# A change to a kernel

A Trainium2 kernel in Tile. Each change is traced through the code before it is run; then its result is given, and at the end why.

## The inputs

From the reference program:

~~~python
D_MODEL = 1024
BATCH = 1
SEQ = 512
DEPTH = 2
CHUNK = 64
Q_BLOCK = 128
EPS = 1e-6
ML_HEADS = 4
ML_HD = 256
ML_W = ML_HEADS * ML_HD
ML_CONV = 4
GLA_HEADS = 4
GLA_DK = 64
GLA_DV = 128
GLA_WK = GLA_HEADS * GLA_DK
GLA_W = GLA_HEADS * GLA_DV
GLA_RANK = 16
GLA_TAU = 16.0
DSA_HEADS = 4
DSA_HD = 128
DSA_W = DSA_HEADS * DSA_HD
IDX_HEADS = 8
IDX_DIM = 64
TOPK_MAX = 256
REL_BUCKETS = 32
REL_MAX_DIST = 128
D_MIX = ML_W + GLA_W + DSA_W
COLUMN_LAYOUT = (
    ('ml_q', ML_W), ('ml_k', ML_W), ('ml_v', ML_W), ('ml_o', ML_W), ('ml_z', ML_W),
    ('ml_i', ML_HEADS), ('ml_f', ML_HEADS),
    ('gla_q', GLA_WK), ('gla_k', GLA_WK), ('gla_v', GLA_W), ('gla_a', GLA_RANK), ('gla_r', GLA_W),
    ('dsa_q', DSA_W), ('dsa_k', DSA_W), ('dsa_v', DSA_W), ('dsa_z', DSA_W),
    ('idx_q', IDX_HEADS * IDX_DIM), ('idx_k', IDX_DIM), ('idx_w', IDX_HEADS),
)
N_IN = sum(width for _, width in COLUMN_LAYOUT)
kernel_name = 'hybrid_mlstm_gla_dsa_block'
def setup_inputs(seed: int = 0) -> dict:
    key = jax.random.key(seed)
    ks = jax.random.split(key, 16)
    f32 = jnp.float32
    def nrm(k, shape, scale):
        return jax.random.normal(k, shape, f32) * scale
    x = nrm(ks[0], (BATCH, SEQ, D_MODEL), 1.0)
    norm_g = 1.0 + nrm(ks[1], (DEPTH, D_MODEL), 0.02)
    w_in = nrm(ks[2], (DEPTH, D_MODEL, N_IN), D_MODEL ** -0.5)
    ml_conv_w = nrm(ks[3], (DEPTH, ML_CONV, 2 * ML_W), ML_CONV ** -0.5)
    ml_conv_b = nrm(ks[4], (DEPTH, 2 * ML_W), 0.02)
    ml_b_i = nrm(ks[5], (DEPTH, ML_HEADS), 0.1)
    ml_b_f = jnp.linspace(3.0, 6.0, ML_HEADS, dtype=f32)[None, :] + nrm(ks[6], (DEPTH, ML_HEADS), 0.1)
    ml_norm_g = 1.0 + nrm(ks[7], (DEPTH, ML_W), 0.02)
    gla_w_a = nrm(ks[8], (DEPTH, GLA_RANK, GLA_WK), GLA_RANK ** -0.5)
    gla_b_a = nrm(ks[9], (DEPTH, GLA_WK), 0.02)
    gla_norm_g = 1.0 + nrm(ks[10], (DEPTH, GLA_W), 0.02)
    dsa_q_g = 1.0 + nrm(ks[11], (DEPTH, DSA_HD), 0.02)
    dsa_k_g = 1.0 + nrm(ks[12], (DEPTH, DSA_HD), 0.02)
    w_out = nrm(ks[13], (DEPTH, D_MIX, D_MODEL), D_MIX ** -0.5)
    rel_bias = nrm(ks[14], (REL_BUCKETS, DSA_HEADS), 0.2)
    return {'x': x, 'norm_g': norm_g, 'w_in': w_in, 'ml_conv_w': ml_conv_w, 'ml_conv_b': ml_conv_b,
            'ml_b_i': ml_b_i, 'ml_b_f': ml_b_f, 'ml_norm_g': ml_norm_g, 'gla_w_a': gla_w_a,
            'gla_b_a': gla_b_a, 'gla_norm_g': gla_norm_g, 'dsa_q_g': dsa_q_g, 'dsa_k_g': dsa_k_g,
            'w_out': w_out, 'rel_bias': rel_bias}
def setup_inputs(seed=0):
    import zlib
    import numpy as np
    out = dict(_drawn_inputs(seed))
    spreads = {}
    factors = {'ml_conv_b': 7.647,
     'ml_b_i': 64.0,
     'ml_norm_g': 4.67,
     'gla_b_a': 8.0,
     'gla_norm_g': 7.009,
     'dsa_q_g': 8.0,
     'dsa_k_g': 8.0,
     'rel_bias': 19.316}
    for name, (base, spread) in spreads.items():
        noise = np.random.default_rng([zlib.crc32(name.encode()), seed]).standard_normal(out[name].shape)
        drawn = base * np.exp(spread * noise) if base else spread * noise
        out[name] = jnp.asarray(drawn.astype(out[name].dtype))
    for name, factor in factors.items():
        out[name] = (out[name] * factor).astype(out[name].dtype)
    return out
~~~

## The kernel

This version passes the check below. Parts that the changes do not touch are left out, as marked.

~~~python
import math
from contextlib import ExitStack
import numpy as np
import concourse.bass as bass
import concourse.tile as tile
from concourse import mybir
from concourse._compat import with_exitstack
F32 = mybir.dt.float32
F32R = mybir.dt.float32r
U8 = mybir.dt.uint8
BF16 = mybir.dt.bfloat16
AF = mybir.ActivationFunctionType
OP = mybir.AluOpType
AX = mybir.AxisListType
PSUM = bass.MemoryType.PSUM
DRAM = bass.MemoryType.DRAM
S = 512
D = 1024
DEPTH = 2
NB = S // 128
KT = D // 128
EPS = 1e-6
N_IN = 9312
BUCKETS = 32
OFF = dict(ml_q=0, ml_k=1024, ml_v=2048, ml_o=3072, ml_z=4096, ml_i=5120, ml_f=5124,
# ... lines 26 to 28 left out
LEVELS = (64, 32, 16, 8, 4, 2, 1)
AHEAD_LEVELS = 3
RELW = 640
NEG_INADM = -3.0e38
NEG_TAKEN = -3.3e38
NEG_CUT = -3.2e38
NEG_MASK = -1.0e30
# ... lines 36 to 39 left out
    lev = np.zeros((128, len(LEVELS), 32), np.float32)
# ... lines 41 to 45 left out
    half, exact = BUCKETS // 2, BUCKETS // 4
# ... lines 47 to 53 left out
HALVES = (slice(0, 64), slice(64, 128))
MISC = (("idx_k", 64, 0), ("gla_a", 16, 64), ("ml_i", 4, 96), ("ml_f", 4, 100), ("idx_w", 8, 104))
PLAN = (("ml", 0), ("ml", 1), ("ml", 2), ("close", "ml_z", 0, 0), ("ml", 3), ("close", "gla_r", 0, 2), ("dsa_qk", 0),
# ... lines 57 to 59 left out
    def wide(*names):
        order.append(("wide",) + tuple(OFF[n] + 256 * g for n, g in names))
# ... lines 62 to 80 left out
PIECES = {"wide": 4, "out": 4, "in": 2, "gqk": 2, "misc": 1}
WIDTH = {"wide": 512, "out": 512, "in": 256, "gqk": 256, "misc": 128}
# ... lines 83 to 85 left out
    for layer in range(DEPTH):
        w = w_in[layer].reshape(KT, 128, N_IN).transpose(1, 0, 2)
        wo = w_out[layer]
        at = 0
# ... lines 90 to 108 left out
PAR_W = 108
TICK_PE = 1.3
TICK_K, TICK_T = 4, 2
SEMAPHORE, PIPE = 0.2, 0.13
BEHIND = {"sel": ("dve",)}
BACKLOG = {None: 11.0, "sel": 0.3}
ALONE = ("gla", "ml", "sel", "scores")
BUFFERS = {"gla": 6, "dsa": 4, "ml": 4, "mlv": 1, "conv": 2, "qk": 2, "y": 2, "scores": 4, "gates": 5}
PRIORITY = {"conv": 1, "y": -1, "norm": 0, "split": 0, "ml": 0, "mlv": 2, "scores": 0, "gla": 2, "dsa": 2, "sel": 4}
def pack_parameters(p):
    pack = np.zeros((DEPTH, 128, PAR_W), np.float32)
    for layer in range(DEPTH):
# ... lines 121 to 132 left out
def free_size(ap):
    return math.prod(ap.shape[1:])
class Meter:
    def __init__(self, engine, name, clock):
        self.engine, self.name, self.clock = engine, name, clock
    def __getattr__(self, op):
        f = getattr(self.engine, op)
        def call(*args, **kw):
            outs = [args[0]] + [v for k, v in kw.items() if k == "accum_out" and v is not None]
            ins = [v for v in args[1:] if hasattr(v, "ap")]
            ins += [v for k, v in kw.items() if k != "accum_out" and hasattr(v, "ap")]
            self.clock.book(self.name, self.cost(op, args, kw), outs, ins)
            return f(*args, **kw)
        return call
    def cost(self, op, args, kw):
# ... lines 148 to 163 left out
        n = free_size(args[1]) if op == "max" else free_size(out)
        pointers = sum(hasattr(v, "ap") and free_size(v) == 1 for v in (*args[2:], *kw.values()))
        accum = kw.get("accum_out") is not None
        if self.name == "act":
            switch = self.clock.ln != (args[2] == AF.Ln)
# ... lines 169 to 175 left out
class Clock:
    DMA, ISSUE = 3.5, 0.06
    def __init__(self):
        self.at = dict(pe=0.0, act=0.0, dve=0.0, pool=0.0, sync=0.0)
        self.now = 0.0
        self.ln = True
        self.projecting = False
        self.written, self.touched = {}, {}
        self.rings = {}
    def leave(self):
        return 0.085 * self.projecting
    def begin(self):
        self.now = self.at["pe"]
    def ring(self, tag, tile, bufs):
        ring = self.rings.setdefault(tag, [])
        ring.append(tile.name)
        if len(ring) > bufs:
            old = ring.pop(0)
            late = [t for t in self.touched.pop(old, {}).values()]
            self.written.pop(old, None)
            if late:
                t = max(late)
                self.touched.setdefault(tile.name, {})[(0, 1 << 20, 0, 1 << 20)] = t
    @staticmethod
    def box(ap):
        if ap.space == DRAM:
            return 0, 1 << 20, 0, 1 << 20
        (step, parts), free = ap.ap[0], ap.ap[1:]
        p, f = divmod(ap.offset, step)
        return p, p + parts, f, f + sum((n - 1) * s for s, n in free) + 1
    def latest(self, table, engine, ap):
        at = table.get(ap.name)
        if not at:
            return 0.0
        p0, p1, f0, f1 = self.box(ap)
        return max((t + (SEMAPHORE if e != engine else 0.0 if e == "pe" else PIPE) for (q0, q1, g0, g1), (t, e) in at.items()
                    if q0 < p1 and p0 < q1 and g0 < f1 and f0 < g1), default=0.0)
    def book(self, engine, cost, outs, ins):
        at = self.at
# ... lines 215 to 226 left out
class Background:
    def __init__(self, clock, buffers):
        self.clock, self.buffers = clock, buffers
        self.tasks = []
    def add(self, gen, kind=None, ready=0.0):
        task = {"gen": gen, "done": False, "kind": kind, "started": False, "ready": ready}
        self.tasks.append(task)
        return task
    def startable(self, task):
        if task["started"]:
            return True
        active = [t["kind"] for t in self.tasks if t["started"]]
        if task["kind"] in ALONE and task["kind"] in active:
            return False
        return sum(BUFFERS.get(k, 0) for k in active + [task["kind"]]) <= self.buffers
    def start(self, gen, kind):
        task = self.add(gen, kind)
        while not self.startable(task):
            self.stall()
        self.step(task)
        return task
    def step(self, task):
        task["started"] = True
        self.clock.begin()
        after = None
        try:
            after = next(task["gen"])
        except StopIteration:
            task["done"] = True
            self.tasks.remove(task)
        task["ready"] = self.clock.at[after] if after else self.clock.now + SEMAPHORE
    def due(self, task):
        late = BACKLOG.get(task["kind"], BACKLOG[None])
        return max(task["ready"], max(self.clock.at[e] for e in BEHIND.get(task["kind"], ("act", "dve", "pool"))) - late)
    def pick(self):
        for task in sorted(self.tasks, key=lambda t: PRIORITY.get(t["kind"], 1)):
            if self.startable(task) and self.due(task) <= self.clock.at["pe"]:
                return task
    def tick(self):
        end = self.clock.at["pe"] + TICK_PE
        task = self.pick()
        while task and self.clock.at["pe"] < end:
            self.step(task)
            task = self.pick()
    def drain(self, *tasks):
        while not all(t["done"] for t in tasks):
            self.stall()
    def stall(self):
        task = self.pick()
        if task:
            self.step(task)
        else:
            self.clock.at["pe"] = min(self.due(t) for t in self.tasks if self.startable(t))
@with_exitstack
def hybrid_kernel(ctx, tc, a, out, dbg=None):
    bass_nc = tc.nc
    clock = Clock()
    class nc:
        tensor = Meter(bass_nc.tensor, "pe", clock)
        scalar = Meter(bass_nc.scalar, "act", clock)
        vector = Meter(bass_nc.vector, "dve", clock)
        gpsimd = Meter(bass_nc.gpsimd, "pool", clock)
        sync = Meter(bass_nc.sync, "sync", clock)
    def D_(name, ap):
        if dbg and name in dbg:
            nc.gpsimd.dma_start(dbg[name], ap)
    ctx.enter_context(tc.manual_schedule())
    N_T4, N_T2 = 10, 19
    W_BUFS, RAWS, LOAD = 12, 2, 4.5
    const = ctx.enter_context(tc.tile_pool(name="const", bufs=1))
    par = ctx.enter_context(tc.tile_pool(name="par", bufs=2))
    wp = ctx.enter_context(tc.tile_pool(name="wp", bufs=2))
    wk = ctx.enter_context(tc.tile_pool(name="wk", bufs=2))
    sm = ctx.enter_context(tc.tile_pool(name="sm", bufs=8))
    dram = ctx.enter_context(tc.tile_pool(name="dram", bufs=2, space=DRAM))
    psp = ctx.enter_context(tc.tile_pool(name="psp", bufs=3, space=PSUM))
    psa = ctx.enter_context(tc.tile_pool(name="psa", bufs=5, space=PSUM))
    def pp(name):
        t = psp.tile([128, 512], F32, tag="pp", name=name)
        clock.ring("pp", t, 3)
        return t
    def pa(name):
        t = psa.tile([128, 512], F32, tag="pa", name=name)
        clock.ring("pa", t, 5)
        return t
    def t4(name, n=1024, dtype=F32):
        return wk.tile([128, 1024], dtype, tag="t4", name=name, bufs=N_T4)[:, 0:n]
    def t2(name, n=512):
        return wk.tile([128, 516], F32, tag="t2", name=name, bufs=N_T2)[:, 0:n]
    def small(name, n=8, bufs=None):
        return sm.tile([128, n], F32, tag=f"s{n}", name=name, bufs=bufs or {1: 10, 4: 8, 8: 8}[n])
    def blocks(t, b):
        return t.rearrange("p (b c) -> p b c", b=b)
    xr = const.tile([128, NB, D], F32, name="xr")
    def load_x(sb):
        nc.sync.dma_start(xr[:, sb, :], a["x"][0, 128 * sb:128 * sb + 128, :])
    load_x(0)
    ident = const.tile([128, 128], F32, name="ident")
    nc.scalar.dma_start(ident, a["c_ident"])
    mhalf = const.tile([128, 8], F32, name="mhalf")
    nc.vector.memset(mhalf, -0.5)
    warm = const.tile([128, 8], F32, name="warm")
    nc.scalar.activation(warm, mhalf, AF.Exp)
    sel0 = const.tile([128, 128], BF16, name="sel0")
    nc.gpsimd.memset(sel0, 0.0)
    nc.gpsimd.memset(sel0[0:64, 64:128], NEG_MASK)
    selt = [sel0] + [const.tile([128, 128 * (i + 1)], BF16, name=f"sel{i}") for i in range(1, NB)]
    head = const.tile([128, 2], F32, name="head")
    nc.vector.memset(head, 0.0)
    for odd, r in enumerate(HALVES):
        nc.vector.memset(head[r, odd:odd + 1], 1.0)
    xhi = const.tile([128, KT, S], F32R, name="xhi")
    xlo = const.tile([128, KT, S], F32R, name="xlo")
    qzs = [const.tile([128, 2, 64 * NB], F32, name=f"qz{i}") for i in range(2)]
    for t in qzs:
        for odd, r in enumerate(HALVES):
            nc.gpsimd.memset(t[r, 1 - odd], 0.0)
    lev = const.tile([128, len(LEVELS), 32], U8, name="lev")
    def rstd_of(ss, n, dim, rs, scale=1.0):
        nc.gpsimd.tensor_scalar(rs, ss, scale / dim, scale * EPS, op0=OP.mult, op1=OP.add)
        nc.gpsimd.tensor_tensor(rs, rs, mhalf[:, :n], op=OP.pow)
    def high_part(ps, hi, gain=None):
        if gain is None:
            nc.scalar.activation(hi, ps, AF.Copy)
        else:
            for c in range(ps.shape[1]):
                nc.scalar.activation(hi[:, c], ps[:, c], AF.Copy, scale=gain[:, c:c + 1])
    def low_part(ps, hi, lo, gain=None):
        if gain is None:
            nc.vector.tensor_sub(lo, ps, hi.bitcast(F32))
        else:
            for c in range(ps.shape[1]):
                nc.vector.scalar_tensor_tensor(lo[:, c], ps[:, c], gain[:, c:c + 1], hi[:, c].bitcast(F32),
                                               op0=OP.mult, op1=OP.subtract)
    def split_task(pieces):
        for ps, hi, _ in pieces:
            high_part(ps, hi)
        yield
        for ps, hi, lo in pieces:
            low_part(ps, hi, lo)
    class Piece:
        def __init__(self, layer, at, n):
            self.layer, self.at, self.n = layer, at, n
            self.raw = self.hi = self.parts = None
            self.loaded = 0.0
    units, to_load = [], []
    for layer in range(DEPTH):
        at = 0
        for spec in group_order():
            units.append((spec, [Piece(layer, at + i, WIDTH[spec[0]]) for i in range(PIECES[spec[0]])]))
            at += PIECES[spec[0]]
            to_load += units[-1][1]
    to_split, half_done, held, wanted = [], [], [], []
    state = {"used": 0, "raw": 0, "unit": 0}
    def w_tile(name, dtype):
        return wp.tile([128, 1024], dtype, tag="w", name=name, bufs=W_BUFS)
    def make_room(most=RAWS):
        while to_load and state["raw"] < most:
            if state["used"] + 1 > W_BUFS - (2 if any(p.hi is None for p in wanted) or not held else 0):
                break
            p = to_load.pop(0)
            state["used"] += 1
            state["raw"] += 1
            p.raw = w_tile("raw", F32)
            nc.sync.dma_start(p.raw, a["w_pack"][p.layer, p.at])
            p.loaded = clock.at["pe"] + LOAD
            to_split.append(p)
    def prepare():
        if half_done:
            p = half_done.pop()
            lo = w_tile("lo", F32R)
            nc.vector.tensor_sub(lo, p.raw, p.hi.bitcast(F32))
# ... lines 399 to 401 left out
            make_room()
        if to_split and to_split[0].loaded <= clock.at["pe"] and state["used"] + 2 <= W_BUFS:
            p = to_split.pop(0)
            state["used"] += 2
            p.hi = w_tile("hi", F32R)
            nc.scalar.activation(p.hi, p.raw, AF.Copy)
            half_done.append(p)
    def need(p):
        while p.parts is None:
            if not half_done:
                clock.at["pe"] = max(clock.at["pe"], to_split[0].loaded)
            prepare()
        return p.parts
    def take(kind, at=None):
        spec, pieces = units[state["unit"]]
        assert spec[0] == kind and (at is None or spec[1] == at), (spec, kind, at)
        state["unit"] += 1
        wanted.extend(pieces)
        held.extend(pieces)
        return pieces
    def give_back():
        p = held.pop(0)
        wanted.remove(p)
        state["used"] -= 2
        make_room()
    bg = Background(clock, N_T2 - 1)
    def tick():
        prepare()
        bg.tick()
    def mm3(ps, lh, ll, rh, rl, first, last):
        nc.tensor.matmul(ps, lhsT=lh, rhs=rh, start=first, stop=False)
        nc.tensor.matmul(ps, lhsT=lh, rhs=rl, start=False, stop=False)
        nc.tensor.matmul(ps, lhsT=ll, rhs=rh, start=False, stop=last)
    def proj_t(pieces, blk, s0=0, last=False):
        ps = pp("pt")
        c = slice(128 * blk, 128 * blk + 128)
        for k in range(KT):
            n = KT // len(pieces)
            wh, wl = need(pieces[k // n])
            mm3(ps[:, s0:S], wh[k % n][:, c], wl[k % n][:, c], xhi[:, k, s0:S], xlo[:, k, s0:S], k == 0, k == KT - 1)
            if last and k % n == n - 1:
                give_back()
            if k % TICK_T == TICK_T - 1 and k < KT - 1:
                tick()
        return ps
    def wide(pieces, f, before=None):
        pss = {}
        def part(sb, i):
            if i == 0:
                if before:
                    before(sb)
                pss[sb] = pp("pn")
            s = slice(128 * sb, 128 * sb + 128)
            wh, wl = need(pieces[i])
            for j in range(2):
                k = 2 * i + j
                mm3(pss[sb], xhi[:, k, s], xlo[:, k, s], wh[j], wl[j], k == 0, k == KT - 1)
            if sb == NB - 1:
                give_back()
            if i == 3:
                f(sb, pss.pop(sb))
            tick()
        lone = NB if before else NB - 2
        for sb in range(lone):
            for i in range(4):
                part(sb, i)
        if not before:
            for i in range(4):
                for sb in range(lone, NB):
                    part(sb, i)
    def chunks_t(pieces, f, s0=0):
        for b in range(2):
            f(b, proj_t(pieces, b, s0, b == 1))
            tick()
    def log_sigmoid(dst, z, tmp):
        nc.vector.scalar_tensor_tensor(tmp, z, -1.0, z, op0=OP.mult, op1=OP.min)
        yield
        nc.scalar.activation(tmp, tmp, AF.Exp)
        nc.scalar.activation(tmp, tmp, AF.Ln, bias=1.0)
        nc.scalar.activation(warm, mhalf, AF.Exp)
        yield
        nc.vector.scalar_tensor_tensor(dst, z, 0.0, tmp, op0=OP.min, op1=OP.subtract)
    skew = dram.tile([4, 128 * RELW], F32, name="skew", bufs=1)
    def bias_rows(h, n):
        rows = skew[h, 128:128 + 128 * (RELW - 1)].rearrange("(p r) -> p r", r=RELW - 1)
        return rows[:, 512 - n:512]
    def build_bias():
# ... lines 489 to 502 left out
        flat = dram.tile([4, RELW], F32, name="flat", bufs=1)
# ... lines 504 to 507 left out
    def load_levels():
        levf = blocks(t2("levf", 32 * len(LEVELS)), len(LEVELS))
        nc.scalar.dma_start(levf, a["c_lev"])
        nc.gpsimd.tensor_copy(lev, levf)
    def norm_in(gain, sb, square):
        xs = t4("xs")
        rs = small("rx", 1)
        if square == "act":
            nc.scalar.activation(xs, xr[:, sb, :], AF.Square, accum_out=rs)
        else:
            nc.vector.tensor_tensor_reduce(xs, xr[:, sb, :], xr[:, sb, :], 1.0, 0.0, op0=OP.mult, op1=OP.add,
                                           accum_out=rs)
        yield
        rstd_of(rs, 1, D, rs)
        yield
        nc.scalar.activation(xs, xr[:, sb, :], AF.Copy, scale=rs)
        yield
        split = []
        for half in range(2):
            ps = pa("psx")
            for j in range(4):
                k = 4 * half + j
                nc.tensor.transpose(ps[:, 128 * j:128 * j + 128], xs[:, 128 * k:128 * k + 128], ident)
            d = (slice(None), slice(4 * half, 4 * half + 4), slice(128 * sb, 128 * sb + 128))
            split.append((blocks(ps, 4), xhi[d], xlo[d], gain[:, 4 * half:4 * half + 4]))
            high_part(split[-1][0], split[-1][1], split[-1][3])
            if half:
                low_part(*split[0])
            yield "pe"
        yield
        low_part(*split[1])
    def load_parameters(layer):
        pv = par.tile([128, PAR_W], F32, name="pv")
        nc.scalar.dma_start(pv, a["par_pack"][layer])
        return pv
    params = []
    def norm_task(layer, sb, ready=0.0):
        return bg.add(norm_in(params[layer][:, 88:96], sb, "act" if sb == 1 else "dve"), "norm", ready)
    norms = []
    make_room(2)
    params.append(load_parameters(0))
    load_x(1)
    make_room(4)
    for sb in (2, 3):
        load_x(sb)
    norms = [norm_task(0, sb, (3.5, 8.5, 13.0, 14.5)[sb]) for sb in range(NB)]
    for stages, at in ((2, 5.0), (1, 6.5), (1, 0.0), (2, 0.0)):
        for _ in range(stages):
            bg.step(norms[0])
        clock.at["pe"] = max(clock.at["pe"], at)
        prepare()
    need(units[0][1][1])
    params.append(load_parameters(1))
    for layer in range(DEPTH):
        L = {}
        pv_ = params[layer]
        cw = blocks(pv_[:, 0:64], 4)
        cb, b_a, gq, b_if = pv_[:, 64:80], pv_[:, 80:82], pv_[:, 82:84], pv_[0:4, 84:86]
        wa = t2("wa", 256)
        nc.scalar.dma_start(wa[64:80], a["gla_w_a"][layer])
        nc.vector.tensor_scalar(gq[:, 0:1], gq[:, 0:1], 128.0 ** -0.5, None, op0=OP.mult)
        def y_part(yt, hns, ps, sb):
# ... lines 570 to 579 left out
                    continue
                m = rs.shape[1] // NB
                n = 256 // m
                for j in range(m):
                    c = slice(n * j, n * j + n)
                    nc.vector.scalar_tensor_tensor(d[:, c], d[:, c], rs[:, m * sb + j:m * sb + j + 1], z[:, c],
                                                   op0=OP.mult, op1=OP.mult)
            yield
            while waiting():
                yield
            if not yt:
                yt.extend([blocks(t4(n, dtype=F32R), 2) for _ in range(2)] for n in ("yhi", "ylo"))
            pt = blocks(pa("psy"), 4)
            for g, (v, _, _) in enumerate(hns):
                for c in range(2):
                    nc.tensor.transpose(pt[:, 2 * g + c], v[:, sb, 128 * c:128 * c + 128], ident)
            d = (slice(None), slice(0, 2), slice(128 * sb, 128 * sb + 128))
            for g, (_, _, gain) in enumerate(hns):
                high_part(pt[:, 2 * g:2 * g + 2], yt[0][g][d], gain)
            yield
            for g, (_, _, gain) in enumerate(hns):
                low_part(pt[:, 2 * g:2 * g + 2], yt[0][g][d], yt[1][g][d], gain)
        def y_group(name, hns, g0=0):
            yt, tasks = [], []
            def part(sb, ps):
                tasks.append(bg.start(y_part(yt, hns, ps, sb), "y"))
            wide(take("wide", OFF[name] + 256 * g0), part)
            return yt, tasks
        def w_out_part(q, yt, tasks, after=None):
            pieces = take("out", 512 * q)
            def chunk(sb, half):
                bg.drain(tasks[sb])
                s = slice(128 * sb, 128 * sb + 128)
                c = slice(512 * half, 512 * half + 512)
                ps = pp("pw")
                for k in range(4):
                    wh, wl = need(pieces[2 * half + k // 2])
                    yhi, ylo = (t[k // 2][:, k % 2, s] for t in yt)
                    mm3(ps, yhi, ylo, wh[k % 2], wl[k % 2], k == 0, k == 3)
                    if k % 2:
                        if sb == NB - 1:
                            give_back()
                        if k == 1:
                            tick()
                nc.vector.tensor_tensor(xr[:, sb, c], ps, xr[:, sb, c], op=OP.add)
                if after == "store":
                    nc.sync.dma_start(out[0, s, c], xr[:, sb, c])
                elif after == "norm" and half:
                    norms.append(norm_task(layer + 1, sb))
                tick()
            for pr in range(2):
                for half in range(2):
                    for sb in (2 * pr, 2 * pr + 1):
                        chunk(sb, half)
        def rank_weights():
            nc.gpsimd.memset(zw.bitcast(F32), 0.0)
            yield
            yield
            yield
            for at in (64, 32):
                nc.scalar.activation(zw[at:at + 16], wa[64:80], AF.Copy)
            yield
            nc.vector.tensor_sub(zw[0:16], wa[64:80], zw[64:80].bitcast(F32))
            yield
        def rank_task(zin, ps):
            for at in (64, 0):
                nc.scalar.activation(zin[at:at + 16], ps, AF.Copy)
            yield
            nc.vector.tensor_sub(zin[32:48], ps, zin[64:80].bitcast(F32))
        def gates_task(misc):
            gates = t2("gates")[0:64]
            nc.gpsimd.memset(gates, 0.0)
            li = t2("li")[0:4]
            zf = t2("zf")[0:4]
            nc.gpsimd.dma_start(li, misc[96:100, :])
            nc.gpsimd.dma_start(zf, misc[100:104, :])
            yield
            yield
            nc.vector.tensor_scalar(li, li, b_if[:, 0:1], None, op0=OP.add)
            nc.vector.tensor_scalar(zf, zf, b_if[:, 1:2], None, op0=OP.add)
            tm = t2("tm")[0:4]
            yield from log_sigmoid(zf, zf, tm)
            bc = t2("bc")[0:4]
            nc.vector.tensor_tensor_scan(bc, zf, zf, 0.0, op0=OP.add, op1=OP.bypass)
            nc.vector.tensor_sub(gates[0:4], li, bc)
            yield
            nc.vector.tensor_tensor_scan(li, gates[0:4], gates[0:4], 0.0, op0=OP.max, op1=OP.bypass)
            nc.vector.tensor_add(tm, bc, li)
            nc.vector.tensor_scalar(li, li, -1.0, None, op0=OP.mult)
            yield
            nc.scalar.activation(gates[32:36], tm, AF.Exp, scale=-1.0)
            negm = dram.tile([4, S], F32, name="negm")
            nc.sync.dma_start(negm, li)
            L["negm"] = negm
            yield
            gn = sm.tile([128, NB, 2, 4], F32, tag="gn", name="gn", bufs=1)
            ps = pa("psg")
            for i in range(NB):
                nc.tensor.transpose(ps[:, 64 * i:64 * i + 64], gates[:, 128 * i:128 * i + 128], ident[0:64, 0:64])
            nc.scalar.activation(gn, ps[:, 0:256].rearrange("p (b t c) -> p b t c", b=NB, t=2)[:, :, :, 0:4], AF.Copy)
            L["gn"] = gn
            D_("gates", gates)
            yield
        def index_weights(misc):
            yield
            iw = small("iw", 32, bufs=1)
            ps = pa("psw")
            for i in range(NB):
                nc.tensor.transpose(ps[:, 128 * i:128 * i + 128], misc[:, 128 * i:128 * i + 128], ident)
            nc.vector.tensor_scalar(blocks(iw, NB), blocks(ps, NB)[:, :, 104:112], 8.0 ** -0.5, None, op0=OP.mult)
            L["iw"] = iw
            yield
        accs = {}
        def scores(i, iqs, ikh, ikl):
            n = 128 * (i + 1)
            iw = L["iw"]
            acc = wk.tile([128, n], F32, tag=f"acc{i}", name=f"acc{i}", bufs=1)
            def add(h, rel):
                sc = iw[:, 8 * i + h:8 * i + h + 1]
                if h == 0:
                    nc.vector.tensor_scalar(acc, rel, sc, None, op0=OP.mult)
                else:
                    nc.vector.scalar_tensor_tensor(acc, rel, sc, acc, op0=OP.mult, op1=OP.add)
            pend = []
            for pair in range(4):
                pss = [pa("pss") for _ in HALVES]
                qs = [iqs[pair // 2][pair % 2][:, odd, 128 * (i - 1):128 * i] for odd in range(2)]
                for q, ps in zip(qs, pss):
                    nc.tensor.matmul(ps[:, 0:n], lhsT=q, rhs=ikh[:, 0:n], start=True, stop=False)
                for r, q, ps in zip(HALVES, qs, pss):
                    nc.tensor.matmul(ps[:, 0:n], lhsT=q[r], rhs=ikl[r, 0:n], start=False, stop=True)
                for p in pend:
                    add(*p)
                pend = []
                for odd, ps in enumerate(pss):
                    rel = t2("relu", n)
                    nc.scalar.activation(rel, ps[:, 0:n], AF.Relu, scale=0.125)
                    pend.append((2 * pair + odd, rel))
                yield
            for p in pend:
                add(*p)
            D_(f"score{i}", acc)
            nc.gpsimd.memset(acc[0:64, n - 64:n], NEG_INADM)
            accs[i] = acc
            yield
        def select(i):
            while i not in accs:
                yield
            acc = accs[i]
            n = 128 * (i + 1)
            for r in range(16):
                m8 = small("m8", 8)
                nc.vector.max(m8, acc)
                nc.vector.match_replace(acc, m8, acc, NEG_TAKEN)
                yield
            nc.vector.tensor_scalar(selt[i], acc, NEG_CUT, NEG_MASK, op0=OP.is_gt, op1=OP.mult)
        def qk_part(dst, ps, sb):
            qn = t2("qn")
            rs = small("rq", 4)
            for c in range(4):
                nc.scalar.activation(blocks(qn, 4)[:, c], blocks(ps, 4)[:, c], AF.Square, accum_out=rs[:, c:c + 1])
            nc.scalar.activation(qn, ps, AF.Copy)
            yield
            rstd_of(rs, 4, 128, rs)
            yield
            for c in range(4):
                nc.scalar.activation(blocks(qn, 4)[:, c], blocks(qn, 4)[:, c], AF.Copy, scale=rs[:, c:c + 1])
            yield
            pt = blocks(pa("psq"), 4)
            for c in range(4):
                nc.tensor.transpose(pt[:, c], qn[:, 128 * c:128 * c + 128], ident)
# ... lines 751 to 754 left out
        def gla_products(cur, qz, hs):
            n = max(32, hs)
            ps = pa("psga")[:, 0:2 * NB * n].rearrange("p (o b l) -> p o b l", o=2, b=NB)
            for blk in range(NB):
                for seg in range(1 if hs == 64 else 2):
                    s, l = 128 * blk + 64 * seg, 64 * blk + 32 * seg
                    nc.tensor.matmul(ps[64 * seg:64 * seg + 64, :, blk], lhsT=cur[:, s:s + 64], rhs=qz[:, :, l:l + n],
                                     start=True, stop=True)
            return ps.rearrange("p o b (n h) -> p (o b) n h", h=hs)
        def gla_task(p, zin, q, k, gv, hns):
# ... lines 765 to 777 left out
            def halves(t, hs):
                return t.rearrange("p (n t h) -> p n t h", t=2, h=hs)
            def differences(hs):
                dec = t2("dec")
                v, cv = halves(dec, hs), halves(cum, hs)
                ref = cv[:, :, 0, hs - 1:hs].to_broadcast([128, S // (2 * hs), hs])
                nc.gpsimd.tensor_tensor(v[:, :, 0, :], ref, cv[:, :, 0, :], op=OP.subtract)
                nc.gpsimd.tensor_tensor(v[:, :, 1, :], cv[:, :, 1, :], ref, op=OP.subtract)
                decs.append((dec, hs))
            def decays():
                dec, hs = decs.pop(0)
                nc.scalar.activation(dec, dec, AF.Exp, scale=1.0 / 16.0)
                cooked.append((dec, hs))
            def weigh():
                dec, hs = cooked[-1]
                v, kv, qv = (halves(t, hs) for t in (dec, k, q))
                nc.vector.tensor_tensor(v[:, :, 0, :], v[:, :, 0, :], kv[:, :, 0, :], op=OP.mult)
                qz = qzs[LEVELS.index(hs) % 2]
                for odd, r in enumerate(HALVES):
                    nc.vector.tensor_tensor(qz[r, odd].rearrange("p (n h) -> p n h", h=hs), v[r, :, 1, :], qv[r, :, 1, :],
                                            op=OP.mult)
            kd = za
            c4 = blocks(cum, NB)
            el = small("el", NB)
            nc.scalar.activation(el, c4[:, :, 127], AF.Exp, scale=1.0 / 16.0)
            nc.gpsimd.tensor_tensor(blocks(kd, NB), c4[:, :, 127:128].to_broadcast([128, NB, 128]), c4, op=OP.subtract)
            differences(LEVELS[0])
            yield
            nc.scalar.activation(kd, kd, AF.Exp, scale=1.0 / 16.0)
            decays()
            differences(LEVELS[1])
            yield
            nc.vector.tensor_mul(kd, kd, k)
# ... lines 811 to 819 left out
            nc.scalar.activation(kdn, pt[:, 0:128 * m], AF.Copy)
            st = blocks(t2("st", 128 * m), m)
            yield
            ps = blocks(pa("psst"), NB)
            for blk in range(m):
                for hh, r in enumerate(HALVES):
                    nc.tensor.matmul(ps[r, blk], lhsT=kdn[:, 128 * blk + 64 * hh:128 * blk + 64 * hh + 64],
                                     rhs=gv[:, blk, 128 * hh:128 * hh + 128], start=True, stop=True)
            for blk in range(m):
                if blk == 0:
                    nc.vector.tensor_copy(st[:, 0], ps[:, 0])
                else:
                    nc.vector.scalar_tensor_tensor(st[:, blk], st[:, blk - 1], el[:, blk:blk + 1], ps[:, blk],
                                                   op0=OP.mult, op1=OP.add)
            att = blocks(t4("att"), 2 * NB)
            nc.gpsimd.memset(att[64:128, :, 0:64], 0.0)
            yield
# ... lines 837 to 867 left out
            rs = sm.tile([128, 2 * NB], F32, tag=f"rg{p}", name="rg", bufs=1)
# ... lines 869 to 953 left out
        def ml_products(h, qT, kT, convs, got, before):
# ... lines 955 to 960 left out
            def weights(j):
                sw = t2("sw", S - 128 * j)
                nc.scalar.activation(sw, nm[:, 128 * j:S], AF.Exp, bias=gn[:, j, 0, h:h + 1])
                return sw
            def causal(sw):
                nc.gpsimd.affine_select(sw[:, 0:128], sw[:, 0:128], pattern=[[1, 128]], compare_op=OP.is_ge,
                                        fill=0.0, base=0, channel_multiplier=-1)
# ... lines 968 to 974 left out
            for j in range(NB):
# ... lines 976 to 987 left out
                hi, lo = (wk.tile([128, n], F32R, tag=f"sw{x}{j}", name=f"sw{x}{j}", bufs=1) for x in "hl")
# ... lines 989 to 998 left out
        def ml_values(h, got, hms):
            while "products" not in got or "values" not in got:
                yield
            gn, swp = L["gn"], got["products"]
            so, va, t_va = got["values"]
            while not all(t["done"] for t in t_va):
                yield
            hm = so
            ss = sm.tile([128, NB], F32, tag=f"rm{h}", name="rm", bufs=1)
            def square(i):
                junk = t2("mjunk", 256)
                nc.scalar.activation(junk, hm[:, i, :], AF.Square, accum_out=ss[:, i:i + 1])
            for i in range(NB):
                o = pa("pom")
                for j in range(i + 1):
                    c = slice(128 * (i - j), 128 * (i - j) + 128)
                    mm3(o[:, 0:258], swp[j][0][:, c], swp[j][1][:, c], va[0][:, j, :], va[1][:, j, :],
                        j == 0, j == i)
                dn = small("dn", 1)
# ... lines 1018 to 1028 left out
            hms[h] = (hm, ss, pv_[:, 96 + 2 * h:98 + 2 * h])
        gv = [blocks(t4("gv"), NB) for _ in range(2)]
        def keep_gv(sb, ps):
            for g in range(2):
                nc.scalar.activation(gv[g][:, sb, :], ps[:, 256 * g:256 * g + 256], AF.Copy)
        zw = par.tile([80, 256], F32R, name="zw", bufs=1)
        t_zw = bg.add(rank_weights())
        wide(take("wide", OFF["gla_v"]), keep_gv, lambda sb: bg.drain(norms[sb]))
        norms.clear()
        if layer == 0:
            load_levels()
        w = take("misc")
        ps = proj_t(w, 0, 0, True)
        misc = t2("misc")
        nc.scalar.activation(misc, ps, AF.Copy)
        iqs = [[blocks(t4("iq", 768, F32R), 2) for _ in range(2)] for _ in range(2)]
        ik = t4("ik", dtype=F32R)
        ikh, ikl = ik[:, 0:512], ik[:, 512:1024]
        low, high = HALVES
        zin = wk.tile([128, 516], F32R, tag="t2", name="zin", bufs=N_T2)[0:80, 0:512]
        nc.gpsimd.memset(zin.bitcast(F32), 0.0)
        t_idx = [bg.start(rank_task(zin, ps[64:80]), "split")]
        t_idx += [bg.start(split_task([(ps[low], ikh[r], ikl[r]) for r in (low, high)]), "split")]
        D_("misc", misc)
        t_iw = bg.add(index_weights(misc))
        t_gates = bg.add(gates_task(misc), "gates")
        tick()
        def split_queries(g):
            def f(b, ps):
                t_idx.append(bg.start(query_task(iqs[g][b], ps[:, 128:512]), "split"))
            return f
        def query_task(d, ps):
            for odd, r in enumerate((low, high)):
                high_part(ps[r], d[r, odd, :])
            yield
            for odd, (r, o) in enumerate(((low, high), (high, low))):
                nc.vector.tensor_sub(d[o, odd, :], ps[r], d[r, odd, :].bitcast(F32))
        for g in range(2):
            chunks_t(take("in", OFF["idx_q"] + 256 * g), split_queries(g), 128)
        bg.drain(t_iw, t_zw, *t_idx)
        t_scores = [bg.add(scores(i, iqs, ikh, ikl), "scores") for i in range(NB - 1, 0, -1)]
        t_sel = {i: bg.add(select(i), "sel") for i in range(NB - 1, 0, -1)}
        hn_g, hn_d, hn_m = {}, {}, {}
        done = {}
        def gla_unit(p):
            bg.buffers -= 2
            q, k = t2("gq"), t2("gk")
            def keep(b, ps):
                nc.scalar.activation((q, k)[b], ps, AF.Copy, scale=(0.125, 1.0)[b])
            chunks_t(take("gqk", p), keep)
            done["gla", p] = [bg.add(gla_task(p, zin, q, k, gv[p], hn_g), "gla")]
        vs, qks = [], []
        def dsa_qk_unit(g):
            dst = [blocks(t4("dqk"), 2) for _ in range(2)]
            t_qk = []
            def part(sb, ps):
                t_qk.append(bg.start(qk_part(dst, ps, sb), "qk"))
            wide(take("wide", OFF["dsa_q"] + 256 * g), part)
            qks.append((dst, t_qk))
            if vs:
                dsa_tasks(g)
        def dsa_v_unit():
            v = [blocks(t4("dsa_v"), NB) for _ in range(2)]
            def part(sb, ps):
                for g in range(2):
                    nc.scalar.activation(v[g][:, sb, :], ps[:, 256 * g:256 * g + 256], AF.Copy)
            wide(take("wide", OFF["dsa_v"]), part)
            vs.extend(v)
            for g in range(len(qks)):
                dsa_tasks(g)
        def dsa_tasks(g):
            (q, k), t_qk = qks[g]
            v = vs[g]
            hn_d[g] = (v, None, None)
            chain = []
            for i in reversed(range(NB)):
                def ready(i=i):
                    return all(t["done"] for t in t_qk + [t_bias]) and (i == 0 or t_sel[i]["done"])
                chain.append(bg.add(dsa_task(g, i, ready, q, k, v, tuple(chain)), "dsa"))
            done["dsa", g] = chain
        states = {}
        def waiting(h=None):
            return not all("products" in st for n, st in states.items() if n != h)
        def products_done(h):
            while waiting(h):
                bg.stall()
        def ml_unit(h):
            got, dst, convs, va, t_va = {}, {}, [], [], []
            states[h] = got
            for which, name in enumerate(("ml_q", "ml_k")):
                def part(b, ps):
                    if which not in dst:
                        if not which:
                            bg.drain(t_gates, *(t_scores if h else ()))
                            products_done(h)
                        dst[which] = [blocks(t4(name, dtype=F32R), 2) for _ in range(2)]
                    convs.append(bg.start(conv(dst[which], ps, b, 8 * which + 2 * h + b), "conv"))
                chunks_t(take("in", OFF[name] + 256 * h), part)
            done["ml", h] = [bg.add(ml_values(h, got, hn_m), "mlv")]
            bg.add(ml_products(h, dst[0], dst[1], convs, got, done["ml", h - 1] if h else []), "ml")
            so = blocks(t4("so"), NB)
            def part(sb, ps):
                d = so[:, sb, :]
                nc.scalar.activation(d, ps[:, 0:256], AF.Tanh, scale=0.5)
                nc.gpsimd.tensor_scalar(d, d, 0.5, 0.5, op0=OP.mult, op1=OP.add)
                if not va:
                    if h:
                        bg.drain(*done["ml", h - 1])
                    va.extend(wk.tile([128, NB, 258], F32R, tag=n, name=n, bufs=1) for n in ("vah", "val"))
                    for t, v in zip(va, (1.0, 0.0)):
                        nc.gpsimd.memset(t[:, :, 256:258].bitcast(F32), v)
                t_va.append(bg.start(split_task([(ps[:, 256:512], va[0][:, sb, 0:256], va[1][:, sb, 0:256])]), "split"))
            wide(take("wide", OFF["ml_o"] + 256 * h), part)
            got["values"] = (so, va, t_va)
        if layer == 0:
            t_bias = bg.add(build_bias())
        for p in range(2):
            gla_unit(p)
        for n, step in enumerate(PLAN):
            if step[0] != "close":
                {"dsa_qk": dsa_qk_unit, "dsa_v": dsa_v_unit, "ml": ml_unit}[step[0]](*step[1:])
                continue
            _, name, g0, quarter = step
            kind, hn = {"gla_r": ("gla", hn_g), "dsa_z": ("dsa", hn_d), "ml_z": ("ml", hn_m)}[name]
            bg.drain(*done[kind, g0], *done[kind, g0 + 1])
            last = n == len(PLAN) - 1
            yt, tasks = y_group(name, [hn[g0], hn[g0 + 1]], g0)
            w_out_part(quarter, yt, tasks, None if not last else "norm" if layer + 1 < DEPTH else "store")
_INS = ["x", "gla_w_a", "rel_bias"]
def host_arrays(inputs):
    arrays = {name: np.ascontiguousarray(inputs[name]) for name in _INS}
    arrays["w_pack"] = pack_weights(np.asarray(inputs["w_in"]), np.asarray(inputs["w_out"]))
    arrays["par_pack"] = pack_parameters({k: np.asarray(v) for k, v in inputs.items()})
    arrays.update(shape_constants())
    return arrays
def kernel(**inputs):
    import concourse.bacc as bacc
    from concourse.bass_utils import run_bass_kernel_spmd
    nc = bacc.Bacc("TRN2", target_bir_lowering=False, num_devices=1)
    arrays = host_arrays(inputs)
    aps = {}
    for name, v in arrays.items():
        aps[name] = nc.dram_tensor(name, v.shape, mybir.dt.from_np(v.dtype), kind="ExternalInput").ap()
    out = nc.dram_tensor("out_0_dram", (1, S, D), F32, kind="ExternalOutput").ap()
# ... lines 1173 to 1177 left out
~~~

## The check

Each version is built for the chip and then run in the instruction-level simulator with its race detector on. The run must end, and the outputs must be finite and agree with the reference within bounds. A version can fail by a data race, a semaphore race, a deadlock, NaN or inf, wrong values, a read of memory that it has not written, or a refusal by the build. The simulator fills memory that was never written with NaN and refuses most reads of bytes that still belong to an earlier tile. Tile gives a tile its slot at its first write; tiles of one tag take their slots in the order in which the code first writes them, while other ready work may be reordered; a deadlock over slots is found when the kernel is built. The race detector takes semaphore waits and drains, with what follows from them, as order. Queue order serves between TensorE's matmuls and transposes, except in the row-tile case below; on another engine it does not order a compute instruction's write after an earlier compute instruction's read, whatever the distance. It also counts as data races, when nothing orders them, two engines on one PSUM bank and 32-partition quadrant, reads included; two matmuls from different row tiles of one tiling mode into one bank and quadrant; and two Pool instructions in which different Q7 cores both read or both write the same 16 partitions, the cores being counted from each operand's start partition. A wait on an engine's compute instruction covers its earlier compute instructions. Most reads of SBUF or PSUM bytes last written under another tensor's name are refused, padding included.

## Change 1, to the kernel above

~~~diff
--- before.py
+++ after.py
@@ -291,8 +291,8 @@
         if dbg and name in dbg:
             nc.gpsimd.dma_start(dbg[name], ap)
     ctx.enter_context(tc.manual_schedule())
-    N_T4, N_T2 = 10, 19
-    W_BUFS, RAWS, LOAD = 12, 2, 4.5
+    N_T4, N_T2 = 9, 19
+    W_BUFS, RAWS, LOAD = 13, 2, 4.5
     const = ctx.enter_context(tc.tile_pool(name="const", bufs=1))
     par = ctx.enter_context(tc.tile_pool(name="par", bufs=2))
     wp = ctx.enter_context(tc.tile_pool(name="wp", bufs=2))
@@ -607,30 +607,36 @@
             return yt, tasks
         def w_out_part(q, yt, tasks, after=None):
             pieces = take("out", 512 * q)
-            def chunk(sb, half):
-                bg.drain(tasks[sb])
+            pss = {}
+            def part(sb, i):
+                half = i // 2
+                if i % 2 == 0:
+                    if not half:
+                        bg.drain(tasks[sb])
+                    pss[sb] = pp("pw")
                 s = slice(128 * sb, 128 * sb + 128)
                 c = slice(512 * half, 512 * half + 512)
-                ps = pp("pw")
-                for k in range(4):
-                    wh, wl = need(pieces[2 * half + k // 2])
+                wh, wl = need(pieces[i])
+                for j in range(2):
+                    k = 2 * (i % 2) + j
                     yhi, ylo = (t[k // 2][:, k % 2, s] for t in yt)
-                    mm3(ps, yhi, ylo, wh[k % 2], wl[k % 2], k == 0, k == 3)
-                    if k % 2:
-                        if sb == NB - 1:
-                            give_back()
-                        if k == 1:
-                            tick()
-                nc.vector.tensor_tensor(xr[:, sb, c], ps, xr[:, sb, c], op=OP.add)
-                if after == "store":
-                    nc.sync.dma_start(out[0, s, c], xr[:, sb, c])
-                elif after == "norm" and half:
-                    norms.append(norm_task(layer + 1, sb))
+                    mm3(pss[sb], yhi, ylo, wh[j], wl[j], k == 0, k == 3)
+                if sb == NB - 1:
+                    give_back()
+                if i % 2:
+                    nc.vector.tensor_tensor(xr[:, sb, c], pss.pop(sb), xr[:, sb, c], op=OP.add)
+                    if after == "store":
+                        nc.sync.dma_start(out[0, s, c], xr[:, sb, c])
+                    elif after == "norm" and half:
+                        norms.append(norm_task(layer + 1, sb))
                 tick()
-            for pr in range(2):
-                for half in range(2):
-                    for sb in (2 * pr, 2 * pr + 1):
-                        chunk(sb, half)
+            for half in range(2):
+                for sb in range(2):
+                    for i in (2 * half, 2 * half + 1):
+                        part(sb, i)
+            for i in range(4):
+                for sb in (2, 3):
+                    part(sb, i)
         def rank_weights():
             nc.gpsimd.memset(zw.bitcast(F32), 0.0)
             yield
~~~

### Trace

1. The diff, hunk by hunk.
 - `N_T4, N_T2 = 10, 19` becomes `9, 19`: tag "t4" in pool wk loses one slot.
 - `W_BUFS` goes from 12 to 13: tag "w" in pool wp gains one slot, and the constant also enters `make_room` and `prepare`.
 - `w_out_part`: `chunk(sb, half)` becomes `part(sb, i)`, with a dict `pss` of "pp" banks. The output rows are taken in another order, and `give_back`, `tick`, the add into `xr`, the store and the norm task move with it.

2. Space. A "t4" tile is 1024 elements of 4 bytes, 4096 bytes per partition; `w_tile` is also 1024 fp32, 4096 bytes. One goes and one comes, so growth is zero.

3. Indices of the new matmuls. The old code used `pieces[2 * half + k // 2]` and `wh[k % 2]`. In the new code i=0 gives half 0, k 0 and 1, piece 0. i=1 gives half 0, k 2 and 3, piece 1. i=2 gives half 1, k 0 and 1, piece 2, and i=3 gives k 2 and 3, piece 3. `wh[j]` with j=k%2 is the same slice. `start` is set at k==0 and `stop` at k==3, so each 512-column group runs over i=0,1 or i=2,3. The column slice `c` follows `half`. The values match the old ones.

4. Coverage. The first loop visits sb 0 and 1 for half 0 with i=0,1, then for half 1 with i=2,3. The second visits i=0..3 with sb 2,3 inside. All 16 (sb, i) pairs occur once. `pss[sb]` is made at even i and popped at odd i, so at i=2 the key is free again.

5. PSUM. Does interleaving sb 2 and 3 open two accumulation groups in one bank? Each `pp` call makes a [128, 512] fp32 tile, exactly one 2 KiB bank. `pss[2]` and `pss[3]` are separate tiles, and the pool has three slots. The Trainium skill's PSUM page says that a first matmul clears the written bits over its own bank only, so the other group keeps its bits. Background work run by `tick` takes banks from `psa`, except that some tasks, such as `y_part`, hold earlier "pp" banks.

6. Can the "pp" slots block? At the first `pw`, the ring has seen four `pn` tiles; the new tile needs one of the earlier three to be free. The old `chunk(0, 0)` made the same request after the same `bg.drain(tasks[0])`. For sb=2 and sb=3 the sequence is drain(2), pp, matmuls, tick, drain(3), pp. By then `pw` of sb 1 half 1 has had its add issued, and tasks 0 to 2 are drained. Task 3 may hold one `pn`, `pss[2]` holds one, and one remains. The second request comes after drain(3). At most two are held when a third is asked for.

7. Drains. `bg.drain(tasks[sb])` is now only at i==0. The later i of that sb come after it, so `yt` rows of sb are issued before they are read. `yt` is unpacked after the first drain, when `yt.extend` has run. The transposed slices at `128 * sb` are the ones the drained task wrote. Tile derives the semaphores from these reads.

8. `give_back`. It pops `held[0]` at sb==3 for each i. Piece 0 is returned in part(3, 0), after part(0..2, 0) have issued. Piece 3 is returned in part(3, 3), the last part of all. Four pops for four pieces, in order, as `held.pop(0)` needs. The weight tile is released only after its issued readers.

9. W_BUFS=13 in the accounting. Can `need` stall with no piece able to split? A raw costs 1, a split adds 2, and the raw comes off later in `prepare` (partly left out). `make_room` holds back 2 while a wanted piece has no `hi` or nothing is held, so a raw raises `used` to at most 11, and `used + 2 <= 13` lets it split. Without the reserve, take one held piece (2), prefetched pieces and raws: 5 pieces and 2 raws make 12, the split is refused at 14, and the next `give_back` brings 10, so the split gives 12. With 6 pieces and one raw `used` is 13; one return gives 11, and the split gives 13. All pieces of the current unit are already split in those states, so the return does come. Apart from the `make_room(4)` at the start, `RAWS` still caps raws at 2. The one extra slot matches the one extra count.

10. "t4" with nine slots. This clock does not model that tag as a limit, so code order must keep live tiles at 9. Early: `gv` 2, four `iq`, `ik` 1, that is 7; one `att` makes 8. `ml_q` of head 0 asks for 2 more, and head 0 does not drain `t_scores`, only `t_gates`. If the scores were still running with an `att` live, 10 would be wanted. However, `t_scores` have priority 0 and were added before two `gla_unit` projections and the first `ml_q` projection, while the gla tasks have priority 2. In the passing code `ml_k` would bring the same state to 12, over 10, so the scores must have ended by then; whether they end one projection earlier rests on the clock.

11. Heads 1 and 2. `products_done(h)` precedes new q and k. At head 1: `gv` 2, `att` 1, `so0` 1, q and k 4, `so1` 1, total 9. At head 2: `gv` 2, `so0`, `so1`, q and k 4, `so2`, total 9, provided that gla pair 1 has let go of `att`. That pair has had the whole of heads 0 and 1 to finish; it would be a tenth tile otherwise.

12. First close, ml_z. `y_part` runs `while waiting(): yield` before `yt.extend`, so the q and k of head 2 are released. Live: `so0`, `so1`, `so2`, `gv` 2, then four of yhi and ylo: 9. It fits with none over. At the gla_r close: `so2`, `so3`, `gv` 2, `yt` 4, total 8.

13. The rest of PLAN is in left-out lines. If both dsa_qk units preceded the second ml_z close, `so2`, `so3`, four `dqk` and four `yt` would make 10; with only one dsa_qk, 8. The printed lines do not decide it, so this remains an open risk of a slot deadlock. At the last close, `dsa_v` 2 (until the transposes are issued), `yt` 4 and `xs` of at most two norms from sb 0 and 1 give 8. The norms of sb 2 and 3 are added only in i=3; by then every task is drained, so `v` is gone and `yt` 4 plus `xs` 4 gives 8.

14. The add and the outputs. `nc.vector.tensor_tensor` reads one PSUM operand and one SBUF operand, as before. The store and norm follow the add of the same row and half, and the norm is added at half 1, i=3, when both halves of `xr[:, sb]` have been issued. The norm list still fills in order 0, 1, 2, 3, as `norms[sb]` expects.

15. Weighing. The rewritten loop closes on every index, bank and release. The riskiest change is the nine-slot "t4" tag: the printed peaks come to exactly 9, held there by `while waiting():` and `products_done(h)`. A tenth live tile could come from an unfinished score or gla task, or from the unseen end of PLAN, and would be a deadlock found at build. The printed lines do not force one, so a pass is forecast with that reservation.

Verdict before the run: it passes the check (chance of passing: 62 in 100).

### Result

The version deadlocked.

~~~text
DeadlockException: Deadlock detected!
Tile ml_k_2222 (needed by I-2400, InstTensorTensor from kernel.py::145) is waiting for a slot of tag 't4' of pool 'wk' (bufs=9); all of that tag's slots are held by att_2122, gv_170, gv_171, ml_k_2221, ml_q_2059, ml_q_2060, so_1173, so_1739, so_2315.
If the tiles on a line above must be live at the same time, raise bufs= for their tag or give some of them another tag.
  line 1179, in kernel: with tile.TileContext(nc) as tc:
~~~

## Trying a fix

Step 11 named this tenth tile. `att_2122`, numbered after head 2's `ml_q` and before its `ml_k`, is gla pair 1's, joined by two `gv`, three `so` and head 2's four q and k: ten for `bufs=9`, set by `N_T4`. Nothing drains that pair; step 10's scores likewise rest on the clock.

~~~diff
--- before.py
+++ after.py
@@ -1120,4 +1120,6 @@
                 bg.stall()
         def ml_unit(h):
+            if h == 2:
+                bg.drain(*done["gla", 1])
             got, dst, convs, va, t_va = {}, {}, [], [], []
             states[h] = got
@@ -1126,5 +1128,5 @@
                     if which not in dst:
                         if not which:
-                            bg.drain(t_gates, *(t_scores if h else ()))
+                            bg.drain(t_gates, *t_scores)
                             products_done(h)
                         dst[which] = [blocks(t4(name, dtype=F32R), 2) for _ in range(2)]
~~~

Draining pair 1 before `states[2]` is set keeps `waiting()` satisfiable. While it runs, two `gv`, two `so`, head 1's four q and k and one `att` make 9; head 2 then also needs 9. Draining the scores at head 0 leaves 8 there. No tile is added, so space is unchanged. The left-out end of `PLAN` may still ask for a tenth tile, and left-out lines may hold other waits; that is the main reservation. Chance of passing: 66 in 100.

The patched version deadlocked.

~~~text
DeadlockException: Deadlock detected!
Tile ylo_4723 (needed by I-4751, InstTensorScalarPtr from kernel.py::145) is waiting for a slot of tag 't4' of pool 'wk' (bufs=9); all of that tag's slots are held by dqk_4317, dqk_4318, dsa_v_4159, dsa_v_4160, so_2503, so_3344, yhi_4720, yhi_4721, ylo_4722.
If the tiles on a line above must be live at the same time, raise bufs= for their tag or give some of them another tag.
  line 1181, in kernel: with tile.TileContext(nc) as tc:
~~~

### A second try, on top of the first

The first try's deadlock is gone: the build has passed head 2, and the same nine-slot limit now shows later, at the place step 13 left open. `ylo_4723` waits in tag `t4`. The holders are `so_2503` and `so_3344`, two `dsa_v`, `dqk_4317` and `dqk_4318`, and three of a group's four y tiles: ten with `ylo_4723`. `PLAN` shows `("dsa_qk", 0)` right after the gla close, and this `dqk` pair is numbered after `dsa_v_4159`, so it is likely group 1. A `dsa_z` close would have drained its readers, so the y tiles are likely those of the `ml_z` close of heads 2 and 3. That close drains only "mlv" tasks. It has to drain `done["dsa", 1]` as well, before `y_group` starts the tasks that make the y tiles.

~~~diff
--- before.py
+++ after.py
@@ -1160,4 +1160,6 @@
             kind, hn = {"gla_r": ("gla", hn_g), "dsa_z": ("dsa", hn_d), "ml_z": ("ml", hn_m)}[name]
             bg.drain(*done[kind, g0], *done[kind, g0 + 1])
+            if kind == "ml" and g0 == 2:
+                bg.drain(*done["dsa", 1])
             last = n == len(PLAN) - 1
             yt, tasks = y_group(name, [hn[g0], hn[g0 + 1]], g0)
~~~

With group 1 drained, its `dqk` pair has no readers left to issue, so the close holds two `so`, two `dsa_v` and four y tiles: 8 of 9. `dsa_v_unit` precedes group 1, so `done["dsa", 1]` exists. The drain adds no tile and waits on selections already queued. The last close counts 8, as step 13 has it. What remains is layer 1, where the clock may order tasks otherwise, and the waits inside the left-out `dsa_task`. Chance of passing: 80 in 100.

The patched version passed the check.

The run confirms that `N_T4 = 9` suffices with these drains, in the simulator only, the version not having been run on a chip. "Nothing drains that pair" is too broad: the `gla_r` close drains it, after head 3. The second try read the left-out end of `PLAN` from tile numbers. Its count of 8 also takes group 0's `dqk` pair as gone: the message lists only one pair, but the added drain does not name group 0, so that rests on the clock or on left-out lines. The patch cures both shortages and gives up overlap of gla and dsa work with the units behind; the `t_scores` drain at head 0 is not proven needed.

## Why change 1 failed

The rule is that a tag has no more live tiles than `bufs`, and a tile gives its slot back only after its last use. When those last uses stand behind the waiting write in the fixed order, the build ends in a deadlock. Ten slots in `N_T4` protected these lines before: at each of the two peaks the messages name ten tiles, and no printed wait held the count to nine. The second peak is the same rule at a later close, with the dsa group's tiles beside the y tiles.

On a chip. The build stops while the instructions are being ordered, so no program exists and nothing reaches a chip.

The trace in hindsight. Step 11 went wrong. It set the tenth tile aside on the assumption that the pair "has had the whole of heads 0 and 1 to finish". Elapsed projections are not a wait. The printed `BUFFERS` and `PRIORITY` lines give "gla" a charge of 6 and priority 2, behind "ml" and "scores" at 0, and `ALONE` keeps the two pairs from running together. No printed `bg.drain` before the `gla_r` close names a gla task, so no printed wait bounded `att`.

Step 12 leaves `att` out of its total of 9 on the same ground. Step 15 repeats the error when it says that `while waiting():` and `products_done(h)` hold the peak at 9: both wait on "products", not on gla tasks.

Step 13 was right to leave a slot deadlock open, and the second run bore it out. Its count took four `dqk` and no `dsa_v`; the run had two of each. In the patched version each of the two peaks has a drain in front of it. Step 10's dependence on the clock was real as reasoning, but neither deadlock came from the scores.

To carry over. When a change lowers `bufs` of a shared tag or keeps more of its tiles live, count every tile that background tasks may still hold, and accept such a tile as released only where something binds its last use to come before the new request, such as a drain of its task.
